# A change to a kernel

A Trainium2 kernel in raw Bass. Each change is traced through the code before it is run; then its result is given, and at the end why.

## The inputs

From the reference program:

~~~python
D_MODEL = 1024
BATCH = 1
SEQ = 256
DEPTH = 1
D_MIX = D_MODEL
GDN_HEADS = 4
GDN_HEAD_DIM = 128
GDN_WIDTH = GDN_HEADS * GDN_HEAD_DIM
CONV_WIDTH = 5
CHUNK = 64
SWA_HEADS = 8
SWA_HEAD_DIM = 64
SWA_WIDTH = SWA_HEADS * SWA_HEAD_DIM
DILATION_PATTERNS = ((128, 1), (512, 4), (2048, 16))
BAND_BLOCK = 64
REL_BUCKETS = 32
REL_MAX_DISTANCE = 1024
D_FF = 2816
EPS = 1e-6
NEG_BIG = -1e30
SPLITS = (3 * GDN_WIDTH, GDN_WIDTH, 2 * GDN_HEADS, 2 * GDN_HEADS, 3 * SWA_WIDTH)
N_IN = sum(SPLITS)
DEPTH_2 = 2
CTX_LEN = 256
GRID_W = 64
HALF = 0.5
N_ADA = 9
CONV_CH = 384
CONV_K = 31
N_HEADS = 8
Q_LORA = 384
KV_LORA = 256
QK_NOPE = 64
QK_ROPE = 32
V_DIM = 64
ROPE_AXIS = QK_ROPE // 2
ROPE_BASE = 10000.0
ATTN_SCALE = (QK_NOPE + QK_ROPE) ** -0.5
Q_BLOCK = 128
FOURIER_GROUPS = 4
FOURIER_GROUP_CH = 128
FOURIER_WIDTH = FOURIER_GROUPS * FOURIER_GROUP_CH
MIX_WIDTH = 2 * CONV_CH + Q_LORA + KV_LORA + QK_ROPE + FOURIER_WIDTH
N_BRANCH = 3
_drawn_inputs = setup_inputs
def setup_inputs(seed=0):
    out = dict(first_inputs(seed))
    for name, value in second_inputs(seed + 1).items():
        if name != "x":
            out[name + "_2"] = value
    return out
def setup_inputs(seed=0):
    import zlib
    import numpy as np
    out = dict(_drawn_inputs(seed))
    spreads = {}
    factors = {'ffn1_norm': 5.448,
     'mix_norm': 4.137,
     'gdn_norm_w': 6.761,
     'q_norm_w': 8.0,
     'k_norm_w': 8.0,
     'rel_bias': 3.091,
     'ffn2_norm': 7.583,
     'final_norm': 2.769,
     'ctx_2': 4.593,
     'g_ffn1_2': 8.0,
     'g_mix_2': 8.0,
     'b_dw_2': 33.544,
     'ln_g_conv_2': 44.355,
     'ln_b_conv_2': 47.88,
     'b_pw_conv_2': 31.231,
     'g_qnorm_2': 8.0,
     'w_uq_2': 2.726,
     'g_kvnorm_2': 8.0,
     'b_fourier_2': 34.124,
     'b_bgate_2': 23.101,
     'g_ffn2_2': 8.0,
     'g_final_2': 7.767}
    for name, (base, spread) in spreads.items():
        noise = np.random.default_rng([zlib.crc32(name.encode()), seed]).standard_normal(out[name].shape)
        drawn = base * np.exp(spread * noise) if base else spread * noise
        out[name] = jnp.asarray(drawn.astype(out[name].dtype))
    for name, factor in factors.items():
        out[name] = (out[name] * factor).astype(out[name].dtype)
    return out
~~~

## The kernel

This version passes the check below. Parts that the changes do not touch are left out, as marked.

~~~python
import math
from contextlib import ExitStack
from dataclasses import dataclass
import numpy as np
import concourse.bass as bass
from concourse import mybir
F32 = mybir.dt.float32
F32R = mybir.dt.float32r
ALU = mybir.AluOpType
ACT = mybir.ActivationFunctionType
AX = mybir.AxisListType.X
D, T, FF = 1024, 256, 2816
NF = FF // 128
EPS = 1e-6
UC = 1024
NR, NH, AHEAD = 4, 3, 2
# ... lines 17 to 25 left out
    at, out = 0, {}
# ... lines 27 to 77 left out
    def get(self):
        assert not all(self.held)
        while self.held[self.n % len(self.held)]:
            self.n += 1
        i = self.n % len(self.held)
        self.n += 1
        self.held[i] = True
        return Place(i, self.free[i])
# ... lines 86 to 90 left out
    def done(self, place, *events):
        self.free[place.i], self.held[place.i] = events, False
# ... lines 93 to 123 left out
        for _ in range(min(start, width - len(active))):
# ... lines 125 to 153 left out
def beside(main, *others):
    for _ in rounds((main, *others), 1 + len(others)):
        pass
class Plan:
    def __init__(self):
        self.steps, self.units, self.at = [], [], 0
        self.PS, self.TM, self.SM = Ring(8), Ring(7), Ring(8)
        self.SS, self.RB = Ring(1), Ring(2)
        self.view, self.lastU = "U0", None
# ... lines 163 to 167 left out
    def add(self, kind, **f):
        self.steps.append(Step(kind, **f))
    def weights(self, pieces):
        units, unit, n = [], [], 0
        for p in pieces:
            if n + p[3] > UC:
                units.append((n, unit))
                unit, n = [], 0
            unit.append((p, n))
            n += p[3]
        units.append((n, unit))
        out = []
        for n, unit in units:
            for i, (p, c) in enumerate(unit):
                out.append((len(self.units), c, p[3], i == len(unit) - 1))
            self.units.append((self.at, n, unit))
            self.at += 128 * n
        return tuple(out)
    def raw_only(self, u):
        return self.units[u][2][0][0][0][:3] == "adt"
    def with_splits(self):
        cut = [u for u in range(len(self.units)) if not self.raw_only(u)]
        place = {u: i for i, u in enumerate(cut)}
        steps, used, done, top, late = [], set(), 0, 0, []
        self.slot = {u: i % NH for u, i in place.items()}
        self.ring = {u: i % NR for u, i in place.items()}
        self.cut = cut
        self.rows = [u for u in range(len(self.units)) if self.raw_only(u)]
        self.over = {u: cut[i - NH] if i >= NH else None for u, i in place.items()}
        for s in self.steps:
            if s.kind == "fetch":
                turns = [s.u]
            elif s.kind == "ahead":
                turns = [top + 1]
            else:
                turns = sorted({wt[0] for wt in s.wts} & place.keys())
            for u in turns:
# ... lines 205 to 211 stand in the diff
            while late and (not late[0][0] or late[0][1] in turns and s.kind not in ("fetch", "ahead")):
                steps.append(Step("split_lo", u=late.pop(0)[1]))
            if s.kind not in ("fetch", "ahead"):
                steps.append(s)
                used |= {wt[0] for wt in s.wts if wt[3]}
# ... lines 217 to 219 left out
    def gemm(self, key, pieces, n, m=128, x=None, need=(), wts=None, b=None, **f):
        b = b or self.PS.get()
        self.add("gemm", key=key, wts=wts or self.weights(pieces), x=x or self.view, n=n, m=m, b=b, need=need, **f)
        if not x:
            self.lastU = ("mm", key)
        return b
    def fetch(self, pieces):
        wts = self.weights(pieces)
        self.add("fetch", u=wts[-1][0])
        return wts
    def pair(self, keys, wts, n, need):
        b, b2 = self.PS.get(), self.PS.get()
        self.add("pair", key=keys, wts=wts, x=self.view, n=n, b=b, b2=b2, need=need)
        self.lastU = ("mm", keys[1])
        self.add("ahead")
        return b, b2
    def begin(self, keys, pieces, order, need, first_st):
        wts, h = self.weights(pieces[0]), order[0]
        b, b2 = self.PS.get(), self.PS.get()
# ... lines 239 to 243 left out
        for _ in range(4):
            next(between, None)
        one = self.weights(pieces[1])
        b3 = self.gemm((keys[2], "first"), None, 256, wts=again(one), o=256 * h)
        for _ in between:
# ... lines 249 to 251 left out
        self.gemm(keys[2], None, 256, wts=one, b=b3, o=256 * h)
# ... lines 253 to 255 left out
        for m, wts in tiles:
# ... lines 257 to 260 left out
        for m, wts in tiles:
# ... lines 262 to 275 left out
        for _ in work:
# ... lines 277 to 282 left out
    def x_add(self, key, n, b, gate, o=0):
        self.add("x_add", key=key, n=n, o=o, b=b, arg=gate)
        self.PS.done(b, ("x_add", key))
    def ada(self, n, junk):
        for l, b in [next(self.adas) for _ in range(n)]:
            self.add("ada", key=(l, b), arg=(l, b) not in self.hold, wts=self.weights([(f"adt{l}", b, 0, 1024)]), need=junk[0].after + junk[1].after)
# ... lines 289 to 295 stand in the diff
            self.add("norm", key=(name, k), n=256, t=t, rb=rb, need=(wait_u,))
            if k:
                self.add("norm_lo", key=(name, k - 1), n=256, t=late)
                self.TM.done(late, ("ul", (name, k - 1)))
            late = t
            if k == 5:
# ... lines 302 to 308 stand in the diff
        for k in range(8):
            t = self.TM.get()
            self.add(kind, key=(name, k, h), n=256, o=256 * h, x=view, t=t, rb=rb, need=(wait_u,), arg=(l, i))
            if k:
                self.add("anorm_lo", key=(name, k - 1, h), n=256, o=256 * h, x=view, t=late, arg=(l, i))
                self.TM.done(late, ("ul", (name, k - 1, h)))
            late = t
            if k < 7:
                yield
        self.add("anorm_lo", key=(name, 7, h), n=256, o=256 * h, x=view, t=late, arg=(l, i))
        self.TM.done(late, ("ul", (name, 7, h)))
        yield
    def halves(self, name):
        return [tuple(("ul", (name, k, h)) for k in range(8)) for h in range(2)]
    def first_of(self, p):
        return [(p + x, k, 0, 128) for k in range(8) for x in "gu"]
# ... lines 325 to 341 stand in the diff
                self.ada(share(turns + 1) - share(turns), junk)
                turns += 1
        self.add("exp_table")
        stat = stat or Stat(self, p, n)
        for m in range(8 if n == 256 else 7):
            if m > 5 and beside:
                for _ in range(4):
                    next(beside)
# ... lines 350 to 355 stand in the diff
            self.TM.done(t, *([("ada_x", self.last_ada)] if self.last_ada else []))
# ... lines 357 to 383 stand in the diff
            yield from self.ada_half(*norm, 0, rb, "fnorm")
            for k in range(8):
                self.add("final1", key=k, rb=rb)
            self.RB.done(rb, ("final1", 7))
            self.RB.done(rc, ("nt", ("n10", 7, 1)))
        self.block2(self.begin_ffn("f10", (1, 0), self.halves("n10"), state))
    def block2(self, begun):
        olds = ("mm", ("f2", "d", 7))
        for l in range(2):
# ... lines 393 to 395 left out
            norm = (f"nm{l}", l, 1, self.lastU, "U0" if l else "U1")
# ... lines 397 to 400 left out
            norm = (f"n2{l}", l, 2, self.lastU, "U0" if l else "U1")
            self.view = norm[-1]
            if l:
# ... lines 404 to 408 left out
                keys = [(p, "g", 0), (p, "u", 0)]
                begun = dict(zip(keys, self.pair(keys, wts, n, self.halves(norm[0])[0])))
                olds = ("mm", (f"wout{l}", 7))
            else:
                wout = lambda m: [(f"wout{l}", k, 128 * m, 128) for k in range(8)]
                second = self.seam((f"wout{l}",), [(m, wout(m)) for m in (5, 6, 7)], f"Y{l}", (), (l, 1), stat, norm)
                begun = self.begin_ffn(p, (0, 1), self.halves(norm[0]), second)
                olds = ("mm", (f"wout{l}", 7, 1))
            stat = self.ffn(p, n, begun, (l, 2), (olds,))
            if not l:
                norm = ("n11", 1, 0, self.lastU, "U1")
                second = self.seam((p, "d"), [(7, self.down(p, 7))], p, (), (l, 2), stat, norm)
                begun = self.begin_ffn("f11", (0, 1), self.halves("n11"), second)
                olds = ("mm", (p, "d", 7, 1))
# ... lines 423 to 443 stand in the diff
        def conv_silu(g):
            while not set(range(4 * g, 4 * g + 4)) <= done:
                yield
            self.add("conv_silu", key=g)
            yield ("A", 1050),
            silued.add(g)
        def gate(h):
# ... lines 451 to 472 left out
        def decay():
            yield from PS.room(2)
            yield from TM.room()
            b, b2, t = PS.get(), PS.get(), TM.get()
# ... lines 477 to 503 left out
        def by_token(i, base, dst):
# ... lines 505 to 507 left out
            b = PS.get()
            self.add("tok_tr", key=(i, base), b=b)
            yield ("P", 1100),
            self.add("tok_out", key=(i, base), b=b, arg=dst, need=(old,))
            PS.done(b, ("tok_out", (i, base)))
            yield ("D", 680),
        def attn_qk(j):
            yield from PS.room(2)
            yield from TM.room(2)
            b = self.gemm(("qk", j), win(2064 + 128 * j), 256)
            t, t2 = TM.get(), TM.get()
            self.add("qk_sq", key=j, b=b, t=t)
            yield split + (("P", 2750), ("A", 400))
            yield from PS.room()
            b2 = PS.get()
            self.add("qk_sum", key=j, t=t, t2=t2, b=b2)
            TM.done(t, ("qk_mm", j))
            PS.done(b2, ("qk_ln", j))
            yield ("P", 430), ("A", 410), ("A", 410)
# ... lines 527 to 531 left out
        def attn_v():
            yield from PS.room(2)
            b, b2 = PS.get(), PS.get()
# ... lines 535 to 576 left out
        def band_out(c):
            while not {2 * c, 2 * c + 1} <= oh:
                yield
            yield from PS.room()
            b = PS.get()
# ... lines 582 to 588 stand in the diff
        first_o, roots = {}, []
        self.add("gain_root")
        self.add("neg", x="UO")
        def delta(order, d):
            i = order if d == 0 else 1 - order
# ... lines 594 to 671 left out
        for _ in rounds([*[delta(o, d) for o in range(2) for d in range(2)], gates(), context()], 6):
# ... lines 673 to 681 left out
        wout = lambda ms, ks: [("wout", k, 128 * m, 128) for m in ms for k in ks]
        banks, need = {}, tuple(("ol", k // 2) if k < 4 else ("bl", k - 4) for k in range(8))
# ... lines 684 to 696 left out
        stat = Stat(self, "wout", 256)
        for m in range(8):
            if m % 2 == 0:
                wts = self.weights(wout((m, m + 1), range(4)))
            b = self.gemm(("wout", m), None, 256, x="UO", need=need, wts=wts[m % 2 * 4:m % 2 * 4 + 4], b=banks[m], start=False,
                          lag=7)
# ... lines 703 to 708 stand in the diff
        PS, TM, SM = self.PS, self.TM, self.SM
        win = lambda c: [(f"win{l}", k, c, 128) for k in range(8)]
        self.add("mix2_load", key=l, n=n, need=(old,))
        QR, KR, PT, AR = Ring(3), Ring(3), Ring(2), Ring(3)
        keys = [("cg", l, 0), ("ca", l, 0), ("cg", l, 1)]
        pieces = [[(f"win{l}", k, c, 128) for k in range(8) for c in (384, 0)], win(512)]
        ctx = iter(())
        if l:
            wts, b, b2 = self.weights(pieces[0]), PS.get(), PS.get()
# ... lines 718 to 721 left out
            first = dict(zip(keys, (b, b2)))
        else:
            first = self.begin(keys, pieces, (0, 1), need, second)
# ... lines 725 to 783 left out
        prepared, todo, krt, begun, gated = {}, {}, set(), [], {}
        def attention():
# ... lines 786 to 850 left out
            def soft(h, s):
# ... lines 852 to 854 left out
                k0, nk = (0, 512) if s == 0 else (256, 256)
# ... lines 856 to 942 left out
        def branch(i, x, wname, nk, done, alone, some=2):
# ... lines 944 to 979 left out
        stat = Stat(self, f"wout{l}", n)
# ... lines 981 to 986 left out
class Stat:
    def __init__(self, plan, name, n, kind="sq"):
        self.p, self.name, self.n, self.i, self.late, self.kind = plan, name, n, 0, None, kind
        self.w = 512 if kind == "sq2" else n
        self.ss, self.halves, self.ended = plan.SS.get(), {}, 0
    def add_(self, src, k, *need):
        p = self.p
        if self.i == 0:
            p.add(self.kind, key=(self.name, 0), n=self.n, x=src, arg=k, t=None, rb=self.ss, need=need)
        else:
            self.settle()
            t = p.TM.get()
            p.add(self.kind, key=(self.name, self.i), n=self.n, x=src, arg=k, t=t, need=need)
            self.late = t
        self.i += 1
# ... lines 1002 to 1008 left out
    def half(self, h, src, m, need):
        p = self.p
        self.settle()
        last, late = self.halves.get(h, (("sq_add", (self.name, self.i - 1)), None))
# ... lines 1013 to 1017 left out
        t, key = p.TM.get(), (self.name, m, h)
# ... lines 1019 to 1030 left out
    def rsqrt_half(self, h, count, rb=None):
        p, name = self.p, (self.name, h)
        last, (key, t) = self.halves[h]
        b = self.ones(name, last, ("sq", key), 256, 256 * h, t)
        rb = rb or p.RB.get()
# ... lines 1036 to 1042 left out
    def rsqrt(self, count, ring=None, o=0):
        p = self.p
        ring = ring or p.RB
        b, rb = self.whole(), ring.get()
        p.add("root", key=self.name, n=self.n, o=o, b=b, rb=rb, arg=(count, "TM" if ring is p.TM else "RB"))
        p.PS.done(b, ("st_ln", self.name))
        return Norm(rb.i, rb.after, self.name)
    def rsqrt_final(self):
        p = self.p
        b, rb = self.whole(), p.RB.get()
# ... lines 1053 to 1055 left out
def again(wts):
    return tuple((u, c, m, False) for u, c, m, _ in wts)
@dataclass(frozen=True)
class Norm(Place):
    name: object
DELTA = {"delta_mm": ("dl_e1", "dl_e2", "dl_e3", "dl_e4", "dl_kkm", "dl_kqm", "dl_tr", "dl_wt0", "dl_y1", "dl_pm", "dl_wm", "dl_wtm",
# ... lines 1062 to 1068 stand in the diff
    def __init__(self):
        self.count, self.value, self.sem = {}, {}, {}
    def up(self, event, *keys, by=1):
        name = SHARED.get(event, event)
        self.count[name] = self.count.get(name, 0) + by
        for k in keys:
            self.value[event, k] = self.count[name]
        return self.sem.get(name), by
    def landed(self, event, *keys):
        return self.up(event, *keys, by=16)
    def at(self, event, key):
        return SHARED.get(event, event), self.value[event, key] if self.sem else 1
# ... lines 1081 to 1087 left out
    def wait_ge(self, name, value):
        if self.seen.get(name, 0) < value:
            self.seen[name] = value
            if self.S.sem:
                self.eng.wait_ge(self.S.sem[name], value)
    def each(self, events):
        for name, key in events:
            self.wait_ge(*self.S.at(name, key))
# ... lines 1096 to 1104 left out
def program(plan, nc, stack, wstream, cols, consts, consts2, bias, xin, cvec, out):
    S = Signals()
    up, at, landed = S.up, S.at, S.landed
    def sb(name, shape, dt=F32, st=None):
        return (st or stack).enter_context(nc.sbuf_tensor(name, shape, dt))
    X = sb("X", [128, 8, 512])
    U = sb("U", [128, 2 * 4096 + 64], F32R)
# ... lines 1112 to 1122 left out
    w_raw = sb("w_raw", [128, NR, UC])
# ... lines 1124 to 1127 left out
    HI = {f"U{i}": U[:, 48 - 48 * i:4144 - 48 * i].rearrange("p (k t) -> p k t", k=8) for i in range(2)}
    LO = {f"U{i}": U[:, 4144 - 48 * i:8240 - 48 * i].rearrange("p (k t) -> p k t", k=8) for i in range(2)}
# ... lines 1130 to 1138 left out
        HI[name], LO[name] = sb(name + "H", shape, F32R, st), sb(name + "L", shape, F32R, st)
    hidden("f1", 256)
    with ExitStack() as st:
# ... lines 1142 to 1148 left out
        with ExitStack() as s2:
            CV = sb("CV", [128, 12, 260], F32, s2)
            QB = sb("QB", [128, 8, 256], F32, s2)
            VB = sb("VB", [128, 2, 512], F32, s2)
            BW = sb("BW", [128, 8, 384], F32, s2)
            PT1 = sb("PT", [128, 3, 2, 256], F32, s2)
            OT1 = sb("OT1", [128, 2, 512], F32, s2)
# ... lines 1156 to 1161 stand in the diff
    for l in range(2):
        n = 512 if l == 0 else 256
        ns = n // 256
        if l:
            hidden("f11", 512)
# ... lines 1167 to 1202 left out
    def col(name, k=0, n=1):
        return PC[:, COL[name][0] + k:COL[name][0] + k + n]
# ... lines 1205 to 1207 left out
    def PS(b, n=512, m=128):
        return banks[b.i][0:m, 0:n]
    def TM(t, n=512, m=128):
        return tmp[0:m, t.i, 0:n]
    def RB(rb, n=512, m=128, o=0):
        return ssb[0:m, 1 + rb.i, o:o + n]
# ... lines 1214 to 1227 left out
    def delta(key):
        order, d = key
# ... lines 1230 to 1258 left out
    def used(u):
        return at("ada" if plan.raw_only(u) else "mm", ("unit", u))
    def source(u):
        start, n, _ = plan.units[u]
        return bass.AP(tensor=wstream.tensor, offset=start, ap=[[n, 128], [1, n]])
    def tensor(pe):
        w = Waits(pe, S)
        for s in plan.steps:
# ... lines 1267 to 1512 left out
            elif k == "soft":
                l, h, s_, i = s.key
                QK, qs = M2[l]["QK"], 256 * s_ + 128 * i
                k0, nk = (0, 512) if s_ == 0 else (256, 256)
# ... lines 1517 to 1529 left out
            elif k == "pv":
                l, h, s_ = s.key
                k0, nk = (0, 512) if s_ == 0 else (256, 256)
# ... lines 1533 to 1568 left out
    def scalar(act):
        w, table = Waits(act, S), None
        for s in plan.steps:
# ... lines 1572 to 1611 left out
            elif k == "root":
                o = TM(s.rb, s.n) if s.arg[1] == "TM" else RB(s.rb, s.n, o=s.o)
                w.wait_ge(*at("st", s.key))
                w.each(s.rb.after)
                act.activation(o, PS(s.b, s.n), ACT.Ln, scale=1.0 / s.arg[0], bias=EPS).then_inc(*up("st_ln", s.key))
                w.wait_ge(*at("st_ln", s.key))
                act.activation(o, o, ACT.Exp, scale=-0.5).then_inc(*up("st_exp", s.key))
            elif k == "neg":
                w.wait_ge(*at("c1", 0))
                w.wait_ge(*at("cn", 0))
                act.activation(neg(s), ident, ACT.Copy, scale=-1e30)
                act.activation(HI[s.x][:, 0:2, :], two(CN[:, 0:512]), ACT.Copy).then_inc(*up("neg", 0))
            elif k == "gain_root":
                v = MODT[:, 296:304]
                w.wait_ge(*at("cols", 0))
                act.activation(v, col("final_norm", 0, 8), ACT.Square).then_inc(*up("gain_a", 0))
# ... lines 1628 to 1630 left out
                act.activation(v, v, ACT.Exp, scale=0.5).then_inc(*up("gain_root", 0))
            elif k == "roots":
                r = [RB(s.rb, 256, o=o) for o in (0, 256)]
                w.wait_ge(*at("st", s.key))
                w.each(s.rb.after)
                act.activation(r[1], PS(s.b)[:, 256:512], ACT.Ln, scale=1.0 / D, bias=EPS * EPS).then_inc(*up("st_ln", s.key))
                w.wait_ge(*at("st_ln", s.key))
                act.activation(r[1], r[1], ACT.Exp, scale=-0.5).then_inc(*up("st_exp", s.key))
# ... lines 1639 to 1644 stand in the diff
                act.activation(HI[s.x][:, s.key[1], 0:s.n], TM(s.t, s.n), ACT.Copy).then_inc(*up("uh", s.key))
            elif k in ("anorm", "fnorm"):
                (l, i), (_, j, h) = s.arg, s.key
                w.wait_ge(*at("nt", s.key))
                w.each(s.need)
                act.activation(HI[s.x][:, j, s.o:s.o + 256], TM(s.t, 256), ACT.Identity,
# ... lines 1651 to 1668 stand in the diff
                               scale=col("conv_w", 5 * s.key)).then_inc(*up("tap0", s.key))
            elif k == "conv_silu":
                v = CQ[:, 4 * s.key:4 * s.key + 4, :]
                for j in range(4 * s.key, 4 * s.key + 4):
                    w.wait_ge(*at("tap", (j, 4)))
                act.activation(v, v, ACT.Silu).then_inc(*up("conv_silu", s.key))
            elif k == "gate_in":
                w.wait_ge(*at("mm", ("in", 12 + s.key)))
                w.each(s.need)
                act.activation(ZG[:, s.key, :], PS(s.b, 256), ACT.Copy).then_inc(*up("gate_in", s.key))
            elif k == "gate_silu":
                w.wait_ge(*at("gate_in", 3))
                act.activation(ZG[:], ZG[:], ACT.Silu).then_inc(*up("gate_silu", 0))
            elif k == "decay_tr":
                w.wait_ge(*at("mm", "decay"))
                w.each(s.t.after)
                act.activation(TM(s.t)[0:16, 0:256], PS(s.arg)[0:16, 0:256], ACT.Copy).then_inc(*up("decay_f", 0))
            elif k == "decay_exp":
# ... lines 1687 to 1689 left out
                act.activation(GAI[2], GAI[1], ACT.Exp, scale=-1.0).then_inc(*up("dec_e", 1))
# ... lines 1691 to 1695 left out
                act.activation(GAI[4], AB(s.b)[:, :, 8:16], ACT.Exp, scale=-1.0).then_inc(*up("dec_e", 3))
# ... lines 1697 to 1733 left out
            elif k == "band_o":
# ... lines 1735 to 1738 left out
                for i in range(2):
                    e = act.activation(OT1[:, i, 64 * h:64 * h + 64], PS(s.b)[:, 64 * i:64 * i + 64], ACT.Copy,
                                       scale=SM(s.sm, 6 + i, 7 + i))
# ... lines 1742 to 1805 left out
            elif k == "lat":
# ... lines 1807 to 1809 left out
                act.activation(HI[f"{x.upper()}{l}"][:, j, :], PS(s.b, s.n), ACT.Copy,
                               scale=col(f"{s.arg}{l}", j)).then_inc(*up("lat_hi", s.key))
# ... lines 1812 to 1838 left out
            elif k == "soft_o":
# ... lines 1840 to 1842 left out
                for i, sm in enumerate(s.arg):
                    w.wait_ge(*at("soft_r", (*s.key, i)))
                    e = act.activation(by_token(l, 2 * s_ + i)[:, 64 * h:64 * h + 64], PS(s.b)[:, 64 * i:64 * i + 64], ACT.Copy,
                                       scale=SM(sm, 3, 4))
# ... lines 1847 to 1860 left out
            elif k == "four_z":
                w.wait_ge(*at("mm", ("fz", *s.key)))
                w.each(s.t.after)
                act.activation(TM(s.t, s.n), PS(s.b, s.n), ACT.Copy).then_inc(*up("four_z", s.key))
            elif k == "four_o":
# ... lines 1866 to 1868 left out
                act.activation(HI[f"FO{l}"][:, j, :], PS(s.b, s.n), ACT.Copy).then_inc(*up("fo_hi", s.key))
            elif k == "bgate":
                l, m, i = s.key
                w.wait_ge(*at("mm", ("bg", l, m, i)))
                w.each(s.t.after)
                act.activation(TM(s.t, s.n), PS(s.b, s.n), ACT.Sigmoid,
                               bias=col(f"b_bg{l}", 8 * i + m)).then_inc(*up("bgate", s.key))
            elif k == "branch" and s.key[2] == 0:
                l, m, i = s.key
                w.wait_ge(*at("y_sum", (l, m)))
                act.activation(HI[f"Y{l}"][:, m, :], TM(s.t, s.n), ACT.Copy).then_inc(*up("yh", (l, m)))
    def vector(dve):
        w = Waits(dve, S)
        for s in plan.steps:
            k = s.kind
            if k == "ada":
                (l, b), u = s.key, s.wts[0][0]
                slot = plan.rows.index(u) % 2
                raw = w_ada[:, slot, :]
# ... lines 1888 to 1896 left out
            elif k == "split_lo":
                u, n = s.u, plan.units[s.u][1]
                w.wait_ge(*at("w_hi", u))
                dve.tensor_tensor(w_lo[:, plan.slot[u], 0:n], w_raw[:, plan.ring[u], 0:n],
                                  w_hi[:, plan.slot[u], 0:n].bitcast(F32), ALU.subtract).then_inc(*up("w_lo", u))
            elif k == "sq_add":
                o = ssb[:, 0, s.o:s.o + s.n]
# ... lines 1904 to 1909 stand in the diff
                w.each(s.t.after)
                dve.scalar_tensor_tensor(out=TM(s.t, s.n), in0=X[:, s.key[1], 0:s.n], scalar=col(s.key[0], s.key[1]),
                                         in1=RB(s.rb, s.n), op0=ALU.mult, op1=ALU.mult).then_inc(*up("nt", s.key))
            elif k == "norm_lo":
                w.wait_ge(*at("uh", s.key))
                dve.tensor_tensor(LO[s.x][:, s.key[1], 0:s.n], TM(s.t, s.n), HI[s.x][:, s.key[1], 0:s.n].bitcast(F32),
                                  ALU.subtract).then_inc(*up("ul", s.key))
            elif k in ("anorm", "fnorm"):
                (l, i), (_, j, h), c = s.arg, s.key, slice(s.o, s.o + 256)
                w.wait_ge(*at("st_exp", s.rb.name))
# ... lines 1920 to 1926 left out
                dve.scalar_tensor_tensor(out=TM(s.t, 256), in0=X[:, j, c], scalar=gain, in1=root, op0=ALU.mult,
                                         op1=ALU.mult).then_inc(*up("nt", s.key))
            elif k == "anorm_lo":
                (l, i), (_, j, h), c = s.arg, s.key, slice(s.o, s.o + 256)
                w.wait_ge(*at("uh", s.key))
                dve.scalar_tensor_tensor(
                    out=LO[s.x][:, j, c], in0=TM(s.t, 256), scalar=MOD[:, l, 24 * i + j, h:h + 1],
                    in1=HI[s.x][:, j, c].bitcast(F32), op0=ALU.add, op1=ALU.subtract).then_inc(*up("ul", s.key))
# ... lines 1935 to 1942 stand in the diff
            elif k == "x_add":
                w.wait_ge(*at("mm", s.key))
                m = s.key[1] if s.key[1] != "d" else s.key[2]
                if s.arg is None:
                    dve.scalar_tensor_tensor(out=X[:, m, 0:s.n], in0=PS(s.b, s.n), scalar=0.5, in1=X[:, m, 0:s.n],
                                             op0=ALU.mult, op1=ALU.add).then_inc(*up("x_add", s.key))
                else:
                    l, i = s.arg
                    for o in range(0, s.n, 256):
                        h, c = (s.o + o) // 256, slice(s.o + o, s.o + o + 256)
                        dve.scalar_tensor_tensor(
                            out=X[:, m, c], in0=PS(s.b)[:, c],
                            scalar=DER[:, l, 3 + i, m, h:h + 1], in1=X[:, m, c], op0=ALU.mult,
                            op1=ALU.add).then_inc(*up("x_add", s.key))
            elif k == "x_add1":
                m = s.key[1]
                w.wait_ge(*at("mm", s.key))
                dve.tensor_tensor(X[:, m, 0:256], X[:, m, 0:256], PS(s.b, 256), ALU.add).then_inc(*up("x_add", s.key))
            elif k == "derive":
# ... lines 1962 to 1965 left out
                w.wait_ge(*at("cols", 0))
# ... lines 1967 to 1974 left out
                if s.key == (0, 0):
                    w.wait_ge(*at("der", s.key))
                    dve.tensor_tensor(MODT[:, 288:296], DER[:, 0, 0, :, 0:1].rearrange("p k v -> p (k v)"),
                                      col("final_norm", 0, 8), ALU.mult).then_inc(*up("gains", 0))
# ... lines 1979 to 2107 left out
                    dve.tensor_copy(SD[d], PS(s.b)).then_inc(*up("dl_s", s.key))
# ... lines 2109 to 2111 left out
                        dve.tensor_copy(OS[:, :, ck], h4(PS(s.b))).then_inc(*up("dl_os", s.key))
                    else:
                        w.wait_ge(*at("dl_os", s.arg))
                        dve.tensor_tensor(OS[:, :, ck], OS[:, :, ck], h4(PS(s.b)), ALU.add).then_inc(*up("dl_os", s.key))
# ... lines 2116 to 2268 left out
    def gpsimd(pool):
        w = Waits(pool, S)
        for s in plan.steps:
            k = s.kind
            if k == "mix1_load":
                w.each(s.need)
                pool.memset(CV[:, :, 0:2], 0.0)
                pool.memset(CV[:, :, 258:260], 0.0).then_inc(*up("cv_pad", 1))
# ... lines 2277 to 2306 left out
            elif k == "mix2_load":
                l, VC = s.key, M2[s.key]["VC"]
                w.each(s.need)
                pool.memset(VC[:, :, :, 0:15], 0.0)
                pool.memset(VC[:, :, :, 271:286], 0.0).then_inc(*up("vc_pad", (l, 1)))
# ... lines 2312 to 2322 stand in the diff
        for i, u in enumerate(plan.rows[:2]):
            sp.dma_start(w_ada[:, i, :], source(u)).then_inc(*landed(f"a{i}", u))
        more, rows = plan.cut[NR:], plan.rows[2:]
        for s in plan.steps:
            if s.kind == "split_lo" and more:
                u = more.pop(0)
                w.wait_ge(*at("w_lo", s.u))
                sp.dma_start(w_raw[:, plan.ring[u], 0:plan.units[u][1]], source(u)).then_inc(*landed(f"w{plan.ring[u]}", u))
            elif s.kind == "ada" and s.arg and rows:
# ... lines 2332 to 2334 left out
                sp.dma_start(w_ada[:, i, :], source(u)).then_inc(*landed(f"a{i}", u))
            elif s.kind == "rows" and rows:
                w.each(s.need)
                for u in (rows.pop(0), rows.pop(0)):
                    i = plan.rows.index(u) % 2
                    sp.dma_start(w_ada[:, i, :], source(u)).then_inc(*landed(f"a{i}", u))
        for k in range(8):
            w.wait_ge(*at("final2", k))
            sp.dma_start(out[:, 256 * k:256 * k + 256], X[:, k, 0:256]).then_inc(*landed("out", k))
# ... lines 2344 to 2347 left out
    with nc.Block() as block:
        @block.sync
        def _(eng):
            sync(eng)
        @block.scalar
        def _(eng):
            scalar(eng)
        @block.vector
        def _(eng):
            vector(eng)
        @block.gpsimd
        def _(eng):
            gpsimd(eng)
        @block.tensor
        def _(eng):
            tensor(eng)
def host_arrays(inputs):
# ... lines 2365 to 2382 left out
    plan = Plan()
    units, total = plan.units, plan.at
    stream = np.empty(total, np.float32)
    for at, n, ps in units:
# ... lines 2387 to 2392 left out
    c1 = {"ffn1_norm": fm(a["ffn1_norm"][0]), "mix_norm": fm(a["mix_norm"][0]), "ffn2_norm": fm(a["ffn2_norm"][0]),
# ... lines 2394 to 2407 left out
    cols = np.empty((128, ncol), np.float32)
    for name, (at, n) in COL.items():
# ... lines 2410 to 2431 left out
~~~

## The check

Each version is built for the chip and then run in the instruction-level simulator with its race detector on. The run must end, and the outputs must be finite and agree with the reference within bounds. A version can fail by a data race, a semaphore race, a deadlock, NaN or inf, wrong values, a read of memory that it has not written, or a refusal by the build. The simulator fills memory that was never written with NaN and refuses most reads of bytes that still belong to an earlier tile. The race detector takes semaphore waits and drains, with what follows from them, as order. Queue order serves between TensorE's matmuls and transposes, except in the row-tile case below; on another engine it does not order a compute instruction's write after an earlier compute instruction's read, whatever the distance. It also counts as data races, when nothing orders them, two engines on one PSUM bank and 32-partition quadrant, reads included; two matmuls from different row tiles of one tiling mode into one bank and quadrant; and two Pool instructions in which different Q7 cores both read or both write the same 16 partitions, the cores being counted from each operand's start partition. A wait on an engine's compute instruction covers its earlier compute instructions. Most reads of SBUF or PSUM bytes last written under another tensor's name are refused, padding included.

## Change 1, to the kernel above

~~~diff
--- before.py
+++ after.py
@@ -205,7 +205,7 @@
                 used |= {wt[0] for wt in s.wts if wt[3] and wt[0] < u}
                 at = place[u] if u in place else place[top] + 1
                 top = max(top, u) if s.kind != "ahead" else top
-                while done < min(at + AHEAD + 1, len(cut)) and (done < NH or cut[done - NH] in used):
+                while done < min(at + (s.n if s.kind == "fetch" and s.n else AHEAD + 1), len(cut)) and (done < NH or cut[done - NH] in used):
                     steps.append(Step("split_hi", u=cut[done]))
                     late.append([s.lag, cut[done]])
                     done += 1
@@ -289,7 +289,18 @@
             self.last_ada = (l, b)
             if b % 24 == 23:
                 self.add("derive", key=(l, b // 24))
-    def norm_to_u(self, name, rb, wait_u):
+    def raw(self, name, view, k, *need):
+        self.add("raw", key=(name, k), x=view, need=need)
+    def raw_begin(self, name, view, keys, wts, stat):
+        need = tuple(("ul", ("raw", name, k)) for k in range(8))
+        b = [self.PS.get() for _ in range(4)]
+        f = dict(x=view, n=256, need=need)
+        self.add("pair", key=(), wts=wts[0][:8], b=b[0], b2=b[1], **f)
+        rb = stat.rsqrt(D)
+        self.add("pair", key=keys[:2], wts=wts[0][8:], k0=4, b=b[0], b2=b[1], **f)
+        self.add("pair", key=keys[2:], wts=wts[1], b=b[2], b2=b[3], **f)
+        return rb, dict(zip(keys, b))
+    def norm_to_u(self, name, rb, wait_u, *done):
         late = None
         for k in range(8):
             t = self.TM.get()
@@ -302,7 +313,7 @@
                 self.add("ahead")
         self.add("norm_lo", key=(name, 7), n=256, t=late)
         self.TM.done(late, ("ul", (name, 7)))
-        self.RB.done(rb, ("nt", (name, 7)))
+        self.RB.done(rb, ("nt", (name, 7)), *done)
         return tuple(("ul", (name, k)) for k in range(8))
     def ada_half(self, name, l, i, wait_u, view, h, rb, kind="anorm"):
         late = None
@@ -325,17 +336,20 @@
     def begin_ffn(self, p, order, need, first_st):
         return self.begin([(p, "g", 0), (p, "u", 0), (p, "g", 1)],
                           [self.first_of(p), [(p + "g", k, 128, 128) for k in range(8)]], order, need, first_st)
+    def second_of(self, p):
+        return [(p + x, k, 128, 128) for k in range(8) for x in "gu"]
     def down(self, p, m):
         return [(p + "d", k, 128 * m, 128) for k in range(NF)]
-    def ffn(self, p, n, begun, gate, old, stat=None, beside=None):
+    def ffn(self, p, n, begun, gate, old, stat=None, beside=None, raw=None, rb=None):
         turns, share = 0, lambda i: min(i * ADA[p] // ADAS[p], ADA[p])
         junk = self.TM.take(5, 6)
         for j in range(NF):
             g, u = (begun.get((p, x, j)) or self.gemm((p, x, j), [(p + x, k, 128 * j, 128) for k in range(8)], n)
                     for x in "gu")
             t = self.TM.get()
-            self.add("ffn_h", key=(p, j), n=n, b=g, b2=u, t=t, need=old)
-            self.PS.done(g, ("silu", (p, j)))
+            late = rb if j < 2 else None
+            self.add("ffn_h", key=(p, j), n=n, b=g, b2=u, t=t, need=old, rb=late)
+            self.PS.done(g, ("g_r" if late else "silu", (p, j)))
             self.PS.done(u, ("hm", (p, j)))
             self.TM.done(t, ("hl", (p, j)))
             if j:
@@ -350,6 +364,8 @@
             b = self.gemm((p, "d", m), self.down(p, m), n, x=p, need=tuple(("hl", (p, k)) for k in range(NF)))
             self.x_add((p, "d", m), n, b, gate)
             stat.add_("X", m, ("x_add", (p, "d", m)))
+            if raw:
+                self.raw(*raw, m, ("x_add", (p, "d", m)))
             self.ada(share(turns + 1) - share(turns), junk)
             turns += 1
         for t in junk:
@@ -357,27 +373,33 @@
         return stat
     def whole(self):
         self.add("load")
+        wts = [self.weights(self.first_of("f1")), self.weights(self.second_of("f1"))]
+        for k in range(4):
+            self.raw("ffn1_norm", "UO", k, ("x", 0))
+        self.add("fetch", u=wts[0][0][0], n=1)
+        for k in range(4, 8):
+            self.raw("ffn1_norm", "UO", k, ("x1", 0))
+        self.add("fetch", u=wts[0][-1][0])
         stat = Stat(self, "x", 256)
         for k in range(8):
-            stat.add_("X", k, ("x", 0))
-        wts = self.fetch(self.first_of("f1"))
-        rb = stat.rsqrt(D)
-        need = self.norm_to_u("ffn1_norm", rb, None)
+            stat.add_("X", k, ("x" if k < 4 else "x1", 0))
+        rb, begun = self.raw_begin("ffn1_norm", "UO", [("f1", x, j) for j in range(2) for x in "gu"], wts, stat)
+        self.norm_to_u("ffn1_norm", rb, None, ("hm", ("f1", 1)))
         self.add("cs")
-        keys = [("f1", "g", 0), ("f1", "u", 0)]
-        stat = self.ffn("f1", 256, dict(zip(keys, self.pair(keys, wts, 256, need))), None, ())
-        wts = self.fetch([("win", k, 128 * j, 128) for k in range(8) for j in range(2)])
-        rb = stat.rsqrt(D)
-        need = self.norm_to_u("mix_norm", rb, self.lastU)
-        rc, stat = self.mix1(wts, need)
-        wts = self.fetch(self.first_of("f2"))
-        rb = stat.rsqrt(D)
-        need = self.norm_to_u("ffn2_norm", rb, self.lastU)
-        keys = [("f2", "g", 0), ("f2", "u", 0)]
-        begun = dict(zip(keys, self.pair(keys, wts, 256, need)))
+        stat = self.ffn("f1", 256, begun, None, (), raw=("mix_norm", "UO"), rb=rb)
+        pieces = [[("win", k, 128 * (j + i), 128) for k in range(8) for i in range(2)] for j in (0, 2)]
+        wts = [self.weights(pieces[0]), self.weights(pieces[1])]
+        self.add("fetch", u=wts[0][-1][0])
+        rb, first = self.raw_begin("mix_norm", "UO", [("in", j) for j in range(4)], wts, stat)
+        self.norm_to_u("mix_norm", rb, self.lastU, ("conv_r", 3))
+        rc, stat = self.mix1(first, rb)
+        wts = [self.weights(self.first_of("f2")), self.weights(self.second_of("f2"))]
+        self.add("fetch", u=wts[0][-1][0])
+        rb, begun = self.raw_begin("ffn2_norm", "UR", [("f2", x, j) for j in range(2) for x in "gu"], wts, stat)
+        self.norm_to_u("ffn2_norm", rb, self.lastU, ("hm", ("f2", 1)))
         norm = ("n10", 0, 0, ("mm", ("f2", "u", NF - 1)), "U1")
         stat = Stat(self, "f2", 256, "sq2")
-        stat = self.ffn("f2", 256, begun, None, (("mm", ("wout", 7)),), stat, self.ada_half(*norm, 1, rc))
+        stat = self.ffn("f2", 256, begun, None, (("mm", ("wout", 7)),), stat, self.ada_half(*norm, 1, rc), rb=rb)
         self.view = "U1"
         def state():
             rb = stat.rsqrt_final()
@@ -423,21 +445,20 @@
         rb = stat.rsqrt(D)
         for k in range(8):
             self.add("final2", key=k, rb=rb)
-    def mix1(self, wts, need):
+    def mix1(self, first, rb):
         self.add("mix1_load", need=(("mm", ("f1", "d", 7)),))
         win = lambda c, m=128: [("win", k, c, m) for k in range(8)]
         PS, TM, SM = self.PS, self.TM, self.SM
         PT = Ring(3)
-        first = self.pair([("in", 0), ("in", 1)], wts, 256, need)
         done, silued, qk, kv, qn, vb = set(), set(), [], [], set(), []
         old, split, oh = ("mm", ("f1", "d", 7)), (("A", 1050), ("D", 1250)), set()
         def conv(j):
-            if j > 1:
+            if j > 3:
                 yield from PS.room()
-            b = first[j] if j < 2 else self.gemm(("in", j), win(128 * j), 256)
-            self.add("conv_in", key=j, b=b, need=(old,))
-            PS.done(b, ("conv_in", j))
-            yield split + (("P", 2750), ("A", 380))
+            b = first["in", j] if j < 4 else self.gemm(("in", j), win(128 * j), 256)
+            self.add("conv_in", key=j, b=b, need=(old,), rb=rb if j < 4 else None)
+            PS.done(b, ("conv_in" if j > 3 else "conv_r", j))
+            yield split + (("P", 2750), ("A", 380)) if j > 3 else (("D", 420),)
             self.add("conv_taps", key=j, need=(old,))
             yield ("A", 500), ("D", 1940)
             done.add(j)
@@ -582,7 +603,7 @@
             self.add("band_out", key=c, b=b, x="UO")
             PS.done(b, ("bl", c))
             yield ("P", 540), ("A", 300), ("D", 420)
-        order = "c0 c1 q0 q4 v b0 b1 o0 c2 c3 q1 q5 b2 b3 o1 c4 c5 c6 c7 s0 s1 q2 q6 b4 b5 o2 u0 u1 u2 u3 k0 k1 q3 q7 b6 b7 o3 c8 c9 c10 c11 s2 d w0 w1 g0 g1"
+        order = "c0 c1 c2 c3 q0 q4 v b0 b1 o0 q1 q5 b2 b3 o1 c4 c5 c6 c7 s0 s1 q2 q6 b4 b5 o2 u0 u1 u2 u3 k0 k1 q3 q7 b6 b7 o3 c8 c9 c10 c11 s2 d w0 w1 g0 g1"
         kinds = dict(c=conv, g=gate, q=attn_qk, b=band, o=band_out, s=conv_silu, u=unit, k=lambda i: by_token(i, 4, "K"),
                      w=lambda i: by_token(i, 8, "V"))
         paced([attn_v() if t == "v" else decay() if t == "d" else kinds[t[0]](int(t[1:])) for t in order.split()])
@@ -703,6 +724,7 @@
             self.add("x_add1", key=("wout", m), n=256, b=b)
             PS.done(b, ("x_add", ("wout", m)))
             stat.add_("X", m, ("x_add", ("wout", m)))
+            self.raw("ffn2_norm", "UR", m, ("x_add", ("wout", m)))
         return roots[0], stat
     def mix2(self, l, n, second, need, old):
         ns = n // 256
@@ -1062,7 +1084,7 @@
                       "dl_vnm", "dl_sm", "dl_o"),
          "delta_act": ("dl_x", "dl_y", "dl_cols", "dl_q", "dl_uu", "dl_w0", "dl_yy", "dl_p", "dl_wt", "dl_vn"),
          "delta_dve": ("dl_g", "dl_gq", "dl_t", "dl_it", "dl_i", "dl_p0", "dl_w", "dl_vb",
-                       "dl_s", "dl_os"),
+                       "dl_s", "dl_os", "conv_r", "g_r", "h_r"),
          "delta_pool": ("dl_ul", "dl_kb", "dl_kd")}
 SHARED = {event: sem for sem, events in DELTA.items() for event in events}
 class Signals:
@@ -1156,6 +1178,9 @@
             CB = sb("CB", [128, 128 + 768], F32, s2)
         GT_ = sb("GDN", [128, 4, 7, 512], F32, st)
     bd, mult, amask = CB[:, 0:128], CB[:, 128:512], CB[:, 512:896]
+    with ExitStack() as st:
+        sb("URgap", [128, 11616], F32, st)
+        HI["UR"], LO["UR"] = sb("URH", [128, 8, 256], F32R, st), sb("URL", [128, 8, 256], F32R, st)
     hidden("f2", 256)
     hidden("f10", 512)
     M2 = []
@@ -1639,6 +1664,11 @@
                 act.activation(r[0], PS(s.b)[:, 0:256], ACT.Ln, scale=1.0 / D, bias=EPS).then_inc(*up("st_l1", s.key))
                 w.wait_ge(*at("st_l1", s.key))
                 act.activation(r[0], r[0], ACT.Exp, scale=-0.5).then_inc(*up("st_r1", s.key))
+            elif k == "raw":
+                w.wait_ge(*at("cols", 0))
+                w.each(s.need)
+                act.activation(HI[s.x][:, s.key[1], 0:256], X[:, s.key[1], 0:256], ACT.Copy,
+                               scale=col(*s.key)).then_inc(*up("uh", ("raw", *s.key)))
             elif k == "norm":
                 w.wait_ge(*at("nt", s.key))
                 w.each(e for e in s.need if e)
@@ -1651,18 +1681,22 @@
                                bias=MOD[:, l, 24 * i + j, h:h + 1]).then_inc(*up("uh", s.key))
             elif k == "ffn_h":
                 p, j = s.key
-                w.wait_ge(*at("mm", (p, "g", j)))
-                w.each(s.t.after)
-                act.activation(TM(s.t, s.n), PS(s.b, s.n), ACT.Silu).then_inc(*up("silu", s.key))
+                if s.rb:
+                    w.wait_ge(*at("g_r", s.key))
+                    act.activation(TM(s.t, s.n), TM(s.t, s.n), ACT.Silu).then_inc(*up("silu", s.key))
+                else:
+                    w.wait_ge(*at("mm", (p, "g", j)))
+                    w.each(s.t.after)
+                    act.activation(TM(s.t, s.n), PS(s.b, s.n), ACT.Silu).then_inc(*up("silu", s.key))
                 w.wait_ge(*at("hm", s.key))
                 w.each(s.need)
                 act.activation(HI[p][:, j, :], TM(s.t, s.n), ACT.Copy).then_inc(*up("hh", s.key))
-            elif k == "conv_in":
+            elif k == "conv_in" and not s.rb:
                 w.wait_ge(*at("mm", ("in", s.key)))
                 w.each(s.need)
                 act.activation(CV[:, s.key, 2:258], PS(s.b, 256), ACT.Copy).then_inc(*up("conv_in", s.key))
             elif k == "conv_taps":
-                w.wait_ge(*at("conv_in", s.key))
+                w.wait_ge(*at("conv_in" if s.key > 3 else "conv_r", s.key))
                 w.wait_ge(*at("cv_pad", 1))
                 w.each(s.need)
                 act.activation(CQ[:, s.key, :], CV[:, s.key, 0:256], ACT.Copy,
@@ -1904,6 +1938,17 @@
                 w.wait_ge(*at("sq", s.key))
                 w.each(s.need)
                 dve.tensor_tensor(o, o, TM(s.t, s.n), ALU.add).then_inc(*up("sq_add", s.key))
+            elif k == "raw":
+                w.wait_ge(*at("uh", ("raw", *s.key)))
+                w.each(s.need)
+                dve.scalar_tensor_tensor(out=LO[s.x][:, s.key[1], 0:256], in0=X[:, s.key[1], 0:256], scalar=col(*s.key),
+                                         in1=HI[s.x][:, s.key[1], 0:256].bitcast(F32), op0=ALU.mult,
+                                         op1=ALU.subtract).then_inc(*up("ul", ("raw", *s.key)))
+            elif k == "conv_in" and s.rb:
+                w.wait_ge(*at("mm", ("in", s.key)))
+                w.wait_ge(*at("st_exp", s.rb.name))
+                w.each(s.need)
+                dve.tensor_tensor(CV[:, s.key, 2:258], PS(s.b, 256), RB(s.rb, 256), ALU.mult).then_inc(*up("conv_r", s.key))
             elif k == "norm":
                 w.wait_ge(*at("st_exp", s.rb.name))
                 w.wait_ge(*at("cols", 0))
@@ -1935,8 +1980,16 @@
             elif k == "ffn_h":
                 p, j = s.key
                 h = TM(s.t, s.n)
+                if s.rb:
+                    w.wait_ge(*at("mm", (p, "g", j)))
+                    w.wait_ge(*at("st_exp", s.rb.name))
+                    w.each(s.t.after)
+                    dve.tensor_tensor(h, PS(s.b, s.n), RB(s.rb, s.n), ALU.mult).then_inc(*up("g_r", s.key))
                 w.wait_ge(*at("silu", s.key))
                 w.wait_ge(*at("mm", (p, "u", j)))
+                if s.rb:
+                    dve.tensor_tensor(h, h, RB(s.rb, s.n), ALU.mult).then_inc(*up("h_r", s.key))
+                    w.wait_ge(*at("h_r", s.key))
                 dve.tensor_tensor(h, h, PS(s.b2, s.n), ALU.mult).then_inc(*up("hm", s.key))
                 w.wait_ge(*at("hh", s.key))
                 dve.tensor_tensor(LO[p][:, j, :], h, HI[p][:, j, :].bitcast(F32), ALU.subtract).then_inc(*up("hl", s.key))
@@ -2312,11 +2365,16 @@
     def sync(sp):
         w = Waits(sp, S)
         xs = xin.rearrange("p (c t) -> p c t", c=8)
-        sp.dma_start(X[:, :, 0:256], xs[:, :, 0:256]).then_inc(*landed("x", 0))
+        def weight_in(u):
+            sp.dma_start(w_raw[:, plan.ring[u], 0:plan.units[u][1]], source(u)).then_inc(*landed(f"w{plan.ring[u]}", u))
+        sp.dma_start(X[:, 0:4, 0:256], xs[:, 0:4, 0:256]).then_inc(*landed("x", 0))
         sp.dma_start(PC[:, 0:ncol], cols).then_inc(*landed("cols", 0))
+        weight_in(plan.cut[0])
+        sp.dma_start(X[:, 4:8, 0:256], xs[:, 4:8, 0:256]).then_inc(*landed("x1", 0))
+        weight_in(plan.cut[1])
         sp.dma_start(C1[:], consts[:, 0:256]).then_inc(*landed("c1", 0))
-        for u in plan.cut[:NR]:
-            sp.dma_start(w_raw[:, plan.ring[u], 0:plan.units[u][1]], source(u)).then_inc(*landed(f"w{plan.ring[u]}", u))
+        for u in plan.cut[2:NR]:
+            weight_in(u)
         sp.dma_start(CS[:].rearrange("p v k -> p (v k)"), bass.AP(tensor=cvec.tensor, offset=0, ap=[[0, 128], [1, 2048]])).then_inc(
             *landed("cvec", 0))
         sp.dma_start(X[:, :, 256:512], xs[:, :, 256:512]).then_inc(*landed("x2", 0))
~~~

### Trace

1. The hunks in order.
- `with_splits`: a fetch may carry its own depth `s.n`. It touches w_hi and w_lo slots.
- New `raw` and `raw_begin`: gain-only HI/LO in UO or UR, four PSUM banks, and the root placed between the pairs.
- `norm_to_u`: extra release events for the RB slot.
- `ffn`: `rb` for j < 2, optional raw steps after `x_add`, `g` bank released by `g_r`.
- `whole`: three norms rearranged. `mix1(first, rb)`: c0..c3 use the four begun banks and event `conv_r`, and the order string changes.
- wout: raw steps into UR.
- `DELTA`: `conv_r`, `g_r`, `h_r` join semaphore `delta_dve`.
- UR is allocated behind an 11616-float gap.
- ACT and DVE bodies for `raw`, `ffn_h`, `conv_in`, `conv_taps`.
- sync: X in two DMAs, `x` and `x1`, with weight unit 0 moved between them and unit 1 right behind `x1`.

2. Fetch depth. With n=1, at=0 and `done < 1` gives unit 0 only. The next fetch has u=1, so `done < 4`, stopped at 3 by `done < NH or cut[done - NH] in used`. Pair A (unit 0) makes 0 used. Pair B (unit 1) splits unit 3. Pair C has turns 2 and 3: u=2 splits unit 4, then unit 2 counts as used and u=3 splits unit 5. Unit 5's hi split waits for PE's use of unit 2, while unit 3's split is queued earlier, so no cycle appears.

3. Is the arithmetic equivalent? Raw is x·gain in HI plus the remainder in LO. For j < 2 the code forms silu(g·r), then `h*r` (`h_r`), then times raw u. That equals silu(g·r)·(u·r). conv_in multiplies once by r. The values agree.

4. Loading. Could raw 4..7 read X before it lands? They wait on ("x1", 0). ACT waits on `cols`, and DVE inherits that through `uh`. The sq steps for k ≥ 4 use `x1`, and DVE `norm` reads X after `st_exp`, which follows all sq steps. Closed.

5. Shared semaphore. Only DVE raises `conv_r`, `g_r` and `h_r`, in program order like the other `delta_dve` events, and values are counted in that order. Closed.

6. ffn_h on DVE. `g_r` waits for mm g, `st_exp` and `s.t.after`. ACT waits for `g_r` and applies silu in place. DVE waits for `silu`, writes h·r, and waits for `h_r` before reading h again. The Trainium skill says the DRAIN does not make same-engine read-after-write safe; the wait on `h_r` supplies the order. Bank g is released by `g_r`, its last reader. Closed.

7. RB lifetime. `RB.done` is called with `nt` 7 and also hm(f1,1), conv_r 3 or hm(f2,1), each at or behind the last late reader. Closed.

8. UO reuse. mix_norm raw k writes UO after x_add(f1,d,k), which waited for a later matmul than the f1 pairs. The pairs' reads are finished. The placement of UO against f1's hidden tensors is in lines left out. UR begins at 46464 bytes, past f2's 2·22·256·4 = 45056 bytes. Its overlap with mix1 tensors rests on left-out lines too, so neither gives a finding.

9. conv c0..c3. DVE writes CV after mm, `st_exp` and mm(f1,d,7), and `conv_taps` waits for `conv_r` when the key is at most 3. Banks: four held plus one for the ones matmul, out of eight. Closed.

10. Who orders the first ordinary gemms behind the new contents of U0? Before the change, `need = self.norm_to_u(...)` went into `self.pair(keys, wts, 256, need)`. That pair was the first PE reader of U0, and later gemms needed nothing because PE had already waited for all eight `ul` events. Now the result is discarded: `self.norm_to_u("ffn1_norm", rb, None, ("hm", ("f1", 1)))`. The pairs read x="UO" and wait only for `("ul", ("raw", name, k))`.

11. First trip reading U0 in f1. j=0 and j=1 are in `begun`. j=2 calls `self.gemm((p, x, j), [...], n)`, with x=None so `x or self.view` is U0, and `need=()`. Does another wait cover ul("ffn1_norm", 7)?
- Banks: the pairs take 0..3, the ones matmul presumably 4, and j=2 then takes 5 and 6. These have no earlier user in the printed plan, so no wait on DVE follows.
- PE issues nothing for `ffn_h` 0 or 1, so those steps do not delay it.
- Weights: j=2 g is unit 4 and u is unit 5. By step 2 both hi splits are placed at pair C, ahead of norm step 0. The `ahead` at k == 5 has top=3, at=4, `done < 7`, and adds only unit 6, the weights of j=3 g.

12. Could the lo split of unit 4 fall after norm_lo 7 on DVE, so that the weight wait covers it? Its place depends on `lag`, whose default and countdown are in lines left out. With lag 0 it is queued before pair C. With a countdown per step, about twenty steps (eight norm, eight norm_lo, ahead, cs, two ffn_h) lie before gemm j=2, so a small lag also ends before norm_lo 7. Only a lag held until unit 4's own turn would cover it by accident. No printed line makes that so.

13. The raw `ul` wait is satisfied by the raw steps. They precede the norm steps on DVE, so it covers none of them. `st` runs from PE to ACT and gives no order back. On the printed lines, PE's read of HI/LO["U0"] in gemm ("f1","g",2) is unordered with ACT's `act.activation(HI[s.x]...)` and DVE's `norm_lo` write.

14. Other places. In mix1, `attn_qk(0)` calls `self.gemm(("qk", j), win(...), 256)` with no need while mix_norm rewrites U0. In f2, j=2 repeats the f1 case. The write side is guarded by `self.lastU`; only the read side lost its wait.

15. Weighing. The missing `ul` wait comes first, at f1 j=2. Pairs B and C keep PE busy for some microseconds, so real data may often be in time, but a detector that works by order reports it regardless. Late data would instead show as never-written bytes of U0 in f1. The remaining doubt is the unseen lag rule and the tensor gemm body. The forecast is a data race on U0 between the norm writes and the first gemms after the raw pairs.

Verdict before the run: it fails with a data race (chance of passing: 20 in 100).

### Result

The version read memory that it had not written, or went out of bounds.

~~~text
RuntimeError: Attempt to read data for sbuf tensor U (id: 7) accessed memory that's uninitialized
~~~

## Trying a fix

Steps 10 to 13 found it: the refused tensor `U` (id: 7) holds `HI["U0"]` and `LO["U0"]`, which `("f1", "g", 2)` reads before the norm writes them. One PE wait at the last `norm_lo` also covers step 14's `mix1` and `f2` readers.

~~~diff
--- before.py
+++ after.py
@@ -1290,4 +1290,6 @@
         w = Waits(pe, S)
         for s in plan.steps:
+            if s.kind == "norm_lo" and s.key[1] == 7:
+                w.wait_ge(*at("ul", s.key))
             k = s.kind
             if k in ("gemm", "vproj", "decay_mm"):
~~~

The last `norm_lo` follows all eight HI and LO writes of its norm, so every later PE read of U0 is ordered. The raw pairs stand earlier in the plan and keep their overlap. The norms depend only on earlier PE steps, so no wait cycle appears, and no step or split moves. The remaining risk is a second fault, likely in the left-out placement of UO and UR beside the hidden and mix tensors. Chance of passing: 72 in 100.

The patched version passed the check.

The run confirms that one TensorE wait at each norm's last `norm_lo` suffices in the simulator; the patched version was not run on a chip. It cures the fault: the raw pairs, earlier in the plan, keep their overlap, and no printed TensorE step stands between that wait and the next reader of U0. So far as the printed lines show, the raw pairs give up nothing by it. No run tested the waits for `mix1` and `f2` alone.

## Why change 1 failed

The deciding rule is the Trainium skill's architecture page: engines run independently and only semaphores order them.

Before the change, `self.pair(keys, wts, 256, need)` carried the wait, and later matmuls stood behind it on TensorE's queue. The bytes of U0 that gemm j = 2 reads had no earlier writer in f1, while mix_norm and ffn2_norm would find old data there.

A chip has the same missing order, so matmuls can take stale U0 and give wrong values.

The trace in hindsight. Steps 10 to 13 reached the real cause. Step 15 went wrong in choosing the symptom. It said "real data may often be in time, but a detector that works by order reports it regardless", without comparing the times, although its next sentence named the outcome that came.

The printed costs allow the comparison. `("P", 2750)` for eight 128-column pieces gives about 8.3 µs for the three units of pairs B and C. The norm needs sixteen VectorE operations; at the 420 printed for a similar one that is 6.7 µs, and each `split_lo` queued among them adds 1250. With `split_hi` of unit 5 ahead of the norm's copies on ScalarE and waiting for TensorE's use of unit 2 (step 2), the last chunks of U0 likely land after TensorE wants them (estimate, not run). This was also the first use of these bytes of U0, so late data meant unwritten bytes.

Step 14's further sites, `attn_qk(0)` and j = 2 of f2, were real by the code. Neither was shown by the failing run.

To carry over. When a change moves a queue's first reader to another buffer, find the next reader of the old buffer and check that it still inherits the dropped wait or is ordered by another one. If that buffer has never been written, compare the two engines' work before choosing between a race and an unwritten read.
